# Distribution of the prompt top-k rounds over the VectorE program around the sample digit search and layer-A attention

A Trainium2 kernel in raw Bass, reviewed for correctness before it was run.

## The reference

~~~python
import math
import jax, jax.numpy as jnp
from jax import lax
import numpy as np
D_MODEL = 1024
BATCH = 1
SEQ = 512
DEPTH = 2
DEC_BATCH = 8
DEC_SEQ = 1
PAST_LEN = 1024
PAGE_SIZE = 128
N_HEADS = 16
HEAD_DIM = 64
KV_HEADS_A = 4
KV_HEADS_B = 2
G_A = N_HEADS // KV_HEADS_A
G_B = N_HEADS // KV_HEADS_B
IDX_HEADS = 8
IDX_DIM = 64
TOPK_MAX = 256
WINDOW = 128
Q_BLOCK = 128
N_BUCKETS = 32
MAX_DISTANCE = 128
D_FF = 4 * D_MODEL
ALPHA = (2 * DEPTH) ** 0.25
BETA = (8 * DEPTH) ** -0.25
N_A_LAYERS = (DEPTH + 1) // 2
N_B_LAYERS = DEPTH // 2
LN_EPS = 1e-5
NEG = -1e30
ATTN_SCALE = HEAD_DIM ** -0.5
IDX_SCALE = IDX_HEADS ** -0.5 * IDX_DIM ** -0.5
A_SIZES = [N_HEADS * HEAD_DIM, KV_HEADS_A * HEAD_DIM, KV_HEADS_A * HEAD_DIM, IDX_HEADS * IDX_DIM, IDX_DIM, IDX_HEADS]
A_IN = sum(A_SIZES)
A_SPLIT_POINTS = [int(c) for c in np.cumsum(A_SIZES)[:-1]]
B_SIZES = [N_HEADS * HEAD_DIM, KV_HEADS_B * HEAD_DIM, KV_HEADS_B * HEAD_DIM]
B_IN = sum(B_SIZES)
B_SPLIT_POINTS = [int(c) for c in np.cumsum(B_SIZES)[:-1]]
kernel_name = 'dsa_swa_sink_hybrid_step'
def layer_norm(x, g, b):
    xf = x.astype(jnp.float32)
    mu = jnp.mean(xf, axis=-1, keepdims=True)
    var = jnp.mean(jnp.square(xf - mu), axis=-1, keepdims=True)
    y = (xf - mu) * lax.rsqrt(var + LN_EPS) * g.astype(jnp.float32) + b.astype(jnp.float32)
    return y.astype(x.dtype)
def post_norm(x, sub, g, b):
    return layer_norm(ALPHA * x + sub, g, b)
def squared_relu_mlp(x, w1, w2):
    h = jax.nn.relu(x @ w1)
    return (h * h) @ w2
def t5_bias(table, dist):
    n = jnp.maximum(dist, 0)
    max_exact = N_BUCKETS // 2
    nf = jnp.maximum(n, max_exact).astype(jnp.float32)
    large = max_exact + (jnp.log(nf / max_exact) / math.log(MAX_DISTANCE / max_exact) * (N_BUCKETS - max_exact)).astype(jnp.int32)
    large = jnp.minimum(large, N_BUCKETS - 1)
    bucket = jnp.where(n < max_exact, n, large)
    return table.astype(jnp.float32)[bucket]
def dsa_attend(q, qi, wi, q_pos, idx_keys, gather_kv, topk, table):
    B, Q = q.shape[0], q.shape[1]
    L = idx_keys.shape[1]
    s = jnp.einsum('bqhe,bse->bqhs', qi.astype(jnp.float32), idx_keys.astype(jnp.float32))
    score = jnp.einsum('bqhs,bqh->bqs', jax.nn.relu(s), wi.astype(jnp.float32)) * IDX_SCALE
    admissible = jnp.arange(L, dtype=jnp.int32)[None, :] <= q_pos[:, None]
    score = jnp.where(admissible[None], score, NEG)
    _, idx = lax.top_k(score, topk)
    valid = idx <= q_pos[None, :, None]
    k_sel, v_sel = gather_kv(idx)
    qg = q.reshape(B, Q, KV_HEADS_A, G_A, HEAD_DIM)
    logits = jnp.einsum('bqgrd,bqkgd->bqgrk', qg, k_sel).astype(jnp.float32) * ATTN_SCALE
    bias = t5_bias(table, q_pos[None, :, None] - idx)
    bias = bias.reshape(B, Q, topk, KV_HEADS_A, G_A).transpose(0, 1, 3, 4, 2)
    logits = jnp.where(valid[:, :, None, None, :], logits + bias, NEG)
    p = jax.nn.softmax(logits, axis=-1).astype(v_sel.dtype)
    out = jnp.einsum('bqgrk,bqkgd->bqgrd', p, v_sel)
    return out.reshape(B, Q, N_HEADS * HEAD_DIM)
def a_project(x, w_in, idx_g, idx_b):
    B, S, _ = x.shape
    q, k, v, qi, ki, wi = jnp.split(x @ w_in, A_SPLIT_POINTS, axis=-1)
    q = q.reshape(B, S, N_HEADS, HEAD_DIM)
    k = k.reshape(B, S, KV_HEADS_A, HEAD_DIM)
    v = v.reshape(B, S, KV_HEADS_A, HEAD_DIM)
    qi = qi.reshape(B, S, IDX_HEADS, IDX_DIM)
    ki = layer_norm(ki, idx_g, idx_b)
    return q, k, v, qi, ki, wi
def mixer_a_prompt(x, w_in, w_out, idx_g, idx_b, table):
    B, S, _ = x.shape
    q, k, v, qi, ki, wi = a_project(x, w_in, idx_g, idx_b)
    topk = min(TOPK_MAX, S // 4)
    nb = S // Q_BLOCK
    take = jax.vmap(lambda rows, ids: rows[ids])
    def gather_kv(idx):
        return take(k, idx), take(v, idx)
    def to_blocks(a):
        return a.reshape(B, nb, Q_BLOCK, *a.shape[2:]).swapaxes(0, 1)
    def one_block(args):
        n, qb, qib, wib = args
        q_pos = n * Q_BLOCK + jnp.arange(Q_BLOCK, dtype=jnp.int32)
        return dsa_attend(qb, qib, wib, q_pos, ki, gather_kv, topk, table)
    out = lax.map(one_block, (jnp.arange(nb, dtype=jnp.int32), to_blocks(q), to_blocks(qi), to_blocks(wi)))
    out = out.swapaxes(0, 1).reshape(B, S, N_HEADS * HEAD_DIM)
    return out @ w_out, k, v, ki
def mixer_a_sample(x, layer, cache_k, cache_v, cache_idx_k, page_table, w_in, w_out, idx_g, idx_b, table):
    DB, DS, _ = x.shape
    q, k, v, qi, ki, wi = a_project(x, w_in, idx_g, idx_b)
    past = page_table.shape[1] * PAGE_SIZE
    past_ki = cache_idx_k[layer, page_table].reshape(DB, past, IDX_DIM)
    keys_ki = jnp.concatenate([past_ki, ki.astype(past_ki.dtype)], axis=1)
    topk = min(TOPK_MAX, (past + DS) // 4)
    take = jax.vmap(lambda rows, ids: rows[ids])
    def gather_kv(idx):
        from_past = (idx < past)[..., None, None]
        pi = jnp.minimum(idx, past - 1)
        phys = take(page_table, pi // PAGE_SIZE)
        off = pi % PAGE_SIZE
        ni = jnp.clip(idx - past, 0, DS - 1)
        k_sel = jnp.where(from_past, cache_k[layer, phys, off], take(k, ni).astype(cache_k.dtype))
        v_sel = jnp.where(from_past, cache_v[layer, phys, off], take(v, ni).astype(cache_v.dtype))
        return k_sel, v_sel
    q_pos = past + jnp.arange(DS, dtype=jnp.int32)
    out = dsa_attend(q, qi, wi, q_pos, keys_ki, gather_kv, topk, table)
    return out @ w_out, k, v, ki
def sink_softmax(logits, sink):
    s = jnp.broadcast_to(sink.astype(jnp.float32).reshape(KV_HEADS_B, G_B, 1, 1), logits.shape[:-1] + (1,))
    return jax.nn.softmax(jnp.concatenate([logits, s], axis=-1), axis=-1)[..., :-1]
def b_project(x, w_in):
    B, S, _ = x.shape
    q, k, v = jnp.split(x @ w_in, B_SPLIT_POINTS, axis=-1)
    return (q.reshape(B, S, N_HEADS, HEAD_DIM), k.reshape(B, S, KV_HEADS_B, HEAD_DIM), v.reshape(B, S, KV_HEADS_B, HEAD_DIM))
def mixer_b_prompt(x, w_in, w_out, sink, table):
    B, S, _ = x.shape
    q, k, v = b_project(x, w_in)
    W = WINDOW
    nb = S // W
    qb = q.reshape(B, nb, W, KV_HEADS_B, G_B, HEAD_DIM)
    def band(a):
        ab = a.reshape(B, nb, W, KV_HEADS_B, HEAD_DIM)
        prev = jnp.pad(ab, ((0, 0), (1, 0), (0, 0), (0, 0), (0, 0)))[:, :-1]
        return jnp.concatenate([prev, ab], axis=2)
    keys, vals = band(k), band(v)
    logits = jnp.einsum('bnqgrd,bnkgd->bngrqk', qb, keys).astype(jnp.float32) * ATTN_SCALE
    i = jnp.arange(W, dtype=jnp.int32)
    j = jnp.arange(2 * W, dtype=jnp.int32)
    dist = i[:, None] + W - j[None, :]
    in_window = (dist >= 0) & (dist < WINDOW)
    key_pos = jnp.arange(nb, dtype=jnp.int32)[:, None] * W - W + j[None, :]
    mask = in_window[None] & (key_pos >= 0)[:, None, :]
    bias = t5_bias(table, dist).reshape(W, 2 * W, KV_HEADS_B, G_B).transpose(2, 3, 0, 1)
    logits = jnp.where(mask[None, :, None, None], logits + bias[None, None], NEG)
    p = sink_softmax(logits, sink).astype(vals.dtype)
    out = jnp.einsum('bngrqk,bnkgd->bnqgrd', p, vals).reshape(B, S, N_HEADS * HEAD_DIM)
    wb = min(WINDOW, S)
    return out @ w_out, k[:, S - wb:], v[:, S - wb:]
def mixer_b_sample(x, win_k, win_v, w_in, w_out, sink, table):
    DB, DS, _ = x.shape
    q, k, v = b_project(x, w_in)
    wb = win_k.shape[1]
    keys = jnp.concatenate([win_k, k.astype(win_k.dtype)], axis=1)
    vals = jnp.concatenate([win_v, v.astype(win_v.dtype)], axis=1)
    key_pos = PAST_LEN - wb + jnp.arange(wb + DS, dtype=jnp.int32)
    q_pos = PAST_LEN + jnp.arange(DS, dtype=jnp.int32)
    dist = q_pos[:, None] - key_pos[None, :]
    mask = (dist >= 0) & (dist < WINDOW)
    qg = q.reshape(DB, DS, KV_HEADS_B, G_B, HEAD_DIM)
    logits = jnp.einsum('bqgrd,bkgd->bgrqk', qg, keys).astype(jnp.float32) * ATTN_SCALE
    bias = t5_bias(table, dist).reshape(DS, wb + DS, KV_HEADS_B, G_B).transpose(2, 3, 0, 1)
    logits = jnp.where(mask[None, None, None], logits + bias[None], NEG)
    p = sink_softmax(logits, sink).astype(vals.dtype)
    out = jnp.einsum('bgrqk,bkgd->bqgrd', p, vals).reshape(DB, DS, N_HEADS * HEAD_DIM)
    return out @ w_out, keys[:, -wb:], vals[:, -wb:]
def setup_inputs(seed: int = 0) -> dict:
    key = jax.random.key(seed)
    ks = jax.random.split(key, 24)
    nrm = jax.random.normal
    n_pages = PAST_LEN // PAGE_SIZE
    n_used = DEC_BATCH * n_pages
    n_pool = n_used + n_used // 4
    wb = min(WINDOW, PAST_LEN)
    x_prompt = nrm(ks[0], (BATCH, SEQ, D_MODEL), jnp.float32)
    x_sample = nrm(ks[1], (DEC_BATCH, DEC_SEQ, D_MODEL), jnp.float32)
    cache_k = nrm(ks[2], (N_A_LAYERS, n_pool, PAGE_SIZE, KV_HEADS_A, HEAD_DIM), jnp.float32)
    cache_v = nrm(ks[3], (N_A_LAYERS, n_pool, PAGE_SIZE, KV_HEADS_A, HEAD_DIM), jnp.float32)
    cache_idx_k = nrm(ks[4], (N_A_LAYERS, n_pool, PAGE_SIZE, IDX_DIM), jnp.float32)
    state_win_k = nrm(ks[5], (N_B_LAYERS, DEC_BATCH, wb, KV_HEADS_B, HEAD_DIM), jnp.float32)
    state_win_v = nrm(ks[6], (N_B_LAYERS, DEC_BATCH, wb, KV_HEADS_B, HEAD_DIM), jnp.float32)
    page_table = jax.random.permutation(ks[7], n_pool)[:n_used].reshape(DEC_BATCH, n_pages).astype(jnp.int32)
    rel_bias_table = 0.1 * nrm(ks[8], (N_BUCKETS, N_HEADS), jnp.float32)
    a_col_scale = jnp.concatenate([jnp.ones((A_SIZES[0] + A_SIZES[1],), jnp.float32), jnp.full((A_SIZES[2],), BETA, jnp.float32), jnp.ones((sum(A_SIZES[3:]),), jnp.float32)])
    a_w_in = nrm(ks[9], (N_A_LAYERS, D_MODEL, A_IN), jnp.float32) * D_MODEL ** -0.5 * a_col_scale
    a_w_out = nrm(ks[10], (N_A_LAYERS, N_HEADS * HEAD_DIM, D_MODEL), jnp.float32) * (N_HEADS * HEAD_DIM) ** -0.5 * BETA
    a_idx_ln_g = 1.0 + 0.02 * nrm(ks[11], (N_A_LAYERS, IDX_DIM), jnp.float32)
    a_idx_ln_b = 0.02 * nrm(ks[12], (N_A_LAYERS, IDX_DIM), jnp.float32)
    b_col_scale = jnp.concatenate([jnp.ones((B_SIZES[0] + B_SIZES[1],), jnp.float32), jnp.full((B_SIZES[2],), BETA, jnp.float32)])
    b_w_in = nrm(ks[13], (N_B_LAYERS, D_MODEL, B_IN), jnp.float32) * D_MODEL ** -0.5 * b_col_scale
    b_w_out = nrm(ks[14], (N_B_LAYERS, N_HEADS * HEAD_DIM, D_MODEL), jnp.float32) * (N_HEADS * HEAD_DIM) ** -0.5 * BETA
    b_sink = nrm(ks[15], (N_B_LAYERS, N_HEADS), jnp.float32)
    ln1_g = 1.0 + 0.02 * nrm(ks[16], (DEPTH, D_MODEL), jnp.float32)
    ln1_b = 0.02 * nrm(ks[17], (DEPTH, D_MODEL), jnp.float32)
    ln2_g = 1.0 + 0.02 * nrm(ks[18], (DEPTH, D_MODEL), jnp.float32)
    ln2_b = 0.02 * nrm(ks[19], (DEPTH, D_MODEL), jnp.float32)
    mlp_w1 = nrm(ks[20], (DEPTH, D_MODEL, D_FF), jnp.float32) * D_MODEL ** -0.5 * BETA
    mlp_w2 = nrm(ks[21], (DEPTH, D_FF, D_MODEL), jnp.float32) * D_FF ** -0.5 * BETA
    return {'x_prompt': x_prompt, 'x_sample': x_sample, 'cache_k': cache_k, 'cache_v': cache_v, 'cache_idx_k': cache_idx_k, 'state_win_k': state_win_k, 'state_win_v': state_win_v, 'page_table': page_table, 'rel_bias_table': rel_bias_table, 'a_w_in': a_w_in, 'a_w_out': a_w_out, 'a_idx_ln_g': a_idx_ln_g, 'a_idx_ln_b': a_idx_ln_b, 'b_w_in': b_w_in, 'b_w_out': b_w_out, 'b_sink': b_sink, 'ln1_g': ln1_g, 'ln1_b': ln1_b, 'ln2_g': ln2_g, 'ln2_b': ln2_b, 'mlp_w1': mlp_w1, 'mlp_w2': mlp_w2}
def reference(x_prompt, x_sample, cache_k, cache_v, cache_idx_k, state_win_k, state_win_v, page_table, rel_bias_table, a_w_in, a_w_out, a_idx_ln_g, a_idx_ln_b, b_w_in, b_w_out, b_sink, ln1_g, ln1_b, ln2_g, ln2_b, mlp_w1, mlp_w2):
    B, S, _ = x_prompt.shape
    y_p, y_s = x_prompt, x_sample
    kp, vp, ikp, ks_, vs_, iks = [], [], [], [], [], []
    wkp, wvp, wks, wvs = [], [], [], []
    for i in range(DEPTH):
        j = i // 2
        if i % 2 == 0:
            m_p, k_p, v_p, ik_p = mixer_a_prompt(y_p, a_w_in[j], a_w_out[j], a_idx_ln_g[j], a_idx_ln_b[j], rel_bias_table)
            m_s, k_s, v_s, ik_s = mixer_a_sample(y_s, j, cache_k, cache_v, cache_idx_k, page_table, a_w_in[j], a_w_out[j], a_idx_ln_g[j], a_idx_ln_b[j], rel_bias_table)
            kp.append(k_p.reshape(B, S // PAGE_SIZE, PAGE_SIZE, KV_HEADS_A, HEAD_DIM))
            vp.append(v_p.reshape(B, S // PAGE_SIZE, PAGE_SIZE, KV_HEADS_A, HEAD_DIM))
            ikp.append(ik_p.reshape(B, S // PAGE_SIZE, PAGE_SIZE, IDX_DIM))
            ks_.append(k_s)
            vs_.append(v_s)
            iks.append(ik_s)
        else:
            m_p, wk_p, wv_p = mixer_b_prompt(y_p, b_w_in[j], b_w_out[j], b_sink[j], rel_bias_table)
            m_s, wk_s, wv_s = mixer_b_sample(y_s, state_win_k[j], state_win_v[j], b_w_in[j], b_w_out[j], b_sink[j], rel_bias_table)
            wkp.append(wk_p)
            wvp.append(wv_p)
            wks.append(wk_s)
            wvs.append(wv_s)
        y_p = post_norm(y_p, m_p, ln1_g[i], ln1_b[i])
        y_s = post_norm(y_s, m_s, ln1_g[i], ln1_b[i])
        y_p = post_norm(y_p, squared_relu_mlp(y_p, mlp_w1[i], mlp_w2[i]), ln2_g[i], ln2_b[i])
        y_s = post_norm(y_s, squared_relu_mlp(y_s, mlp_w1[i], mlp_w2[i]), ln2_g[i], ln2_b[i])
    return (y_p, y_s, jnp.stack(kp), jnp.stack(vp), jnp.stack(ikp), jnp.stack(ks_), jnp.stack(vs_), jnp.stack(iks), jnp.stack(wkp), jnp.stack(wvp), jnp.stack(wks), jnp.stack(wvs))
_drawn_inputs = setup_inputs
def setup_inputs(seed=0):
    import zlib
    import numpy as np
    out = dict(_drawn_inputs(seed))
    spreads = {}
    factors = {'rel_bias_table': 8.0, 'a_idx_ln_b': 3.118, 'b_sink': 8.0}
    for name, (base, spread) in spreads.items():
        noise = np.random.default_rng([zlib.crc32(name.encode()), seed]).standard_normal(out[name].shape)
        drawn = base * np.exp(spread * noise) if base else spread * noise
        out[name] = __import__('jax').numpy.asarray(drawn.astype(out[name].dtype))
    for name, factor in factors.items():
        out[name] = (out[name] * factor).astype(out[name].dtype)
    return out
~~~

## The kernel before

This version deadlocked:

~~~text
DeadlockException: Deadlock detected!
simulate(): machine quiescent with 29 timeline(s) still parked — deadlock:
  core 0 I-11759: parked on SemWait { wait: SyncWait { sync_type: semaphore, id: 204, ant_name: Some("pt_mm"), wait_mode: sem_ge_imm, wait_value: Some(13), wait_reg: None }, receive_overhead_ns: 4 }
  core 0 I-1219: parked on SemWait { wait: SyncWait { sync_type: semaphore, id: 153, ant_name: Some("lo_pool"), wait_mode: sem_ge_imm, wait_value: Some(32), wait_reg: None }, receive_overhead_ns: 0 }
  core 0 I-14027: parked on SemWait { wait: SyncWait { sync_type: semaphore, id: 200, ant_name: Some("qk_mm"), wait_mode: sem_ge_imm, wait_value: Some(15), wait_reg: None }, receive_overhead_ns: 11 }
  core 0 I-2573: parked on SemWait { wait: SyncWait { sync_type: semaphore, id: 152, ant_name: Some("hi_done"), wait_mode: sem_ge_imm, wait_value: Some(15), wait_reg: None }, receive_overhead_ns: 35 }
  core 0 I-2574: parked on DeviceAcquire { device: Engine { engine: Pool, component: WAIT_STAGE }, role: OTHER, parts: DeviceParts { mask: 65535, mode: 0 } }
  core 0 I-2575: parked on DeviceAcquire { device: Engine { engine: Pool, component: WAIT_STAGE }, role: OTHER, parts: DeviceParts { mask: 65535, mode: 0 } }
  core 0 I-2576: parked on DeviceAcquire { device: Engine { engine: Pool, component: WAIT_STAGE }, role: OTHER, parts: DeviceParts { mask: 65535, mode: 0 } }
[cut]
~~~

Parts that the change does not touch are left out, as marked.

~~~python
from contextlib import ExitStack
import math
import numpy as np
import concourse.bass as bass
from concourse import mybir
F32 = mybir.dt.float32
F32R = mybir.dt.float32r
I32 = mybir.dt.int32
BF16 = mybir.dt.bfloat16
ALU = mybir.AluOpType
ACT = mybir.ActivationFunctionType
AXX = mybir.AxisListType.X
P = 128
D = 1024
KT = D // P
SEQ, DB = 512, 8
TOK = SEQ + DB
TG = TOK // 2
NH, HD = 16, 64
PAST, PAGE = 1024, 128
NPG = PAST // PAGE
POOL_PAGES = 80
IDXH = 8
TOPK_P, TOPK_S = 128, 256
NB_, MAXD = 32, 128
ALPHA = (2 * 2) ** 0.25
NEG = -1e30
TAKEN = -3.0e38
EPS = 1e-5
QSCALE = HD ** -0.5
ISCALE = IDXH ** -0.5 * HD ** -0.5
QT = SEQ // P
NATW = HD + IDXH + 256
PAIRS = NH // 2
A_IN, A_OUT, MLP0, B_IN, B_OUT, MLP1, U_END = 0, 14, 22, 86, 96, 104, 168
CHUNKS = 4
SKEW, QUART = 768, 32
POOL_LO = (8, 16)
LO_SKIP = POOL_LO[1] - POOL_LO[0]
LO_PIECES = 4
K_ORDER = (0, 2, 4, 6, 1, 3, 5, 7)
KV_PLACE = (9, 10, 7, 8, 0, 1, 2, 3, 4, 5, 6, 12, 13, 11, 14, 9)
PLACES = 15
KV_SPLIT = ((8, 8), (8, 8), (0, 0), (0, 8), (8, 8), (8, 8), (0, 8), (0, 8),
            (4, 6), (4, 6), (4, 6), (4, 6), (8, 8), (4, 6), (4, 6), (4, 6))
V_HALF, V_LATE = (8, 10), (9, 11, 13, 14, 15)
DIGITS, STEPS = 8, 3
STEP = (128.0 / 2048, 8.0 / 2048, 1.0 / 2048)
SLOT_OF = (2, 3, 4, 5, 6, 7, 8, 9, 12, 13, 14)
IDX_SP = 2
FIRST_TILES = {11: (0, 1, 8), 12: (1, 2, 8), 13: (2, 4, 8), 14: (4, 5, 12), 15: (5, 6, 12)}
LAST_SLOTS, FIRST_SLOTS = (2, 3, 0, 1), (4, 5, 2, 3)
STATIC_UNITS = 14
# ... lines 54 to 57 left out
SEVEN = CHUNKS - 1
A11, A12, S4, A22, S3, S1, S2 = range(7)
BANK = {A12: 0, S4: 1, A22: 2, S3: 3, S1: 4, S2: 5, A11: 6}
HOME = (4, 0, 5, 1, 6, 2, 7, 3)
# ... lines 62 to 123 left out
C_ID, C_ONE, C_CAUS, C_WIN, C_WD, C_BLK, C_SAM, C_END = 0, 128, 256, 384, 640, 768, 896, 904
H_SEQ, H_DEC, H_WIN, H_END = 0, 640, 640 + 1025, 640 + 1025 + 128
# ... lines 126 to 141 left out
def digit_steps():
    h = np.tile(np.arange(NH, dtype=np.uint64), DB)
# ... lines 144 to 151 left out
    order = np.tile((PAST + 1 - np.arange(PAST + 1, dtype=np.float32)) / 2048, (P, 1))
    return steps.view(np.float32), order.astype(np.float32)
def program(nc, io):
    with ExitStack() as ctx:
# ... lines 156 to 166 left out
        def sem(name):
            return ctx.enter_context(nc.semaphore(name))
        UQ = place("UQ", [P, 14, TOK])
        YA = place("YA", [P, KT, TOK], at=6 * TOK)
        SEQS = place("SEQS", [16, 640], at=12 * TOK)
        X32 = place("X32", [P, KT, TOK])
        KVX = place("KVX", [P, 2, NPG, 256], at=14 * TOK)
        xw = words[0]
        XH = place("XH", [P, KT, TOK], F32R)
        XL = place("XL", [P, KT, TOK], F32R)
        KVR = [place(f"KVR{n}", [P, NPG, 256], at=xw + n * KT // 2 * TOK) for n in range(4)]
        BT = place("BT", [P, NH, 512], at=xw + 16640)
        KVB = place("KVB", [P, 4, NPG, 256], at=xw + 16640)
        hw = words[0]
        HH = place("HH", [P, KT, TOK], F32R)
        HL = place("HL", [P, KT, TOK], F32R)
        IK = place("IK", [P, 4, 1025], at=hw)
        SR = place("SR", [P, 1025], at=hw + 4104)
        ORD = place("ORD", [P, 1025], at=hw + 4104)
        QB = place("QB", [P, 2176], at=hw + 4104 + 1032)
        PB = place("PB", [P, 3, 1024], at=hw)
        PTB = place("PTB", [P, 2, 1024], at=hw + 3072)
        OV = place("OV", [112, 2, 256], at=hw + 4104 + 1032)
        KVI = place("KVI", [P, 2, NPG, 256], at=hw)
        BT0 = place("BT0", [P, NH, P], at=0)
        MK0 = place("MK0", [P, P], BF16, at=hw + 7472)
        DG = place("DG", [P, P], at=hw + 7344)
        PD = place("PD", [P, 1025], at=hw + 4096)
        KW = BT[:, 0:DB, 0:129]
        PBB = place("PBB", [P, 2, 1024], at=0)
        words[0] = xw + 16640 + NH * 512
        KVW = place("KVW", [P, 2, NPG, 256], at=words[0])
        WHI = place("WHI", [P, 2, KT, P], F32R)
        WLO = place("WLO", [P, 2, KT, P], F32R)
        rw = words[0]
        RL = place("RL", [P, TOK])
        S32 = place("S32", [P, TOK])
        PTD = place("PTD", [P, NPG, P], at=rw)
        WRAW = place("WRAW", [P, 3, KT, P], at=words[0])
        words[0] += 2 * KT * P
        NAT = place("NAT", [P, 5, NATW])
        kw = words[0]
        KID = place("KID", [P, 5, 2, HD])
        KVZ = place("KVZ", [P, NPG, 256], at=kw)
        KIT = place("KIT", [P, TOK])
        DS = place("DS", [P, 1025])
        MSK = place("MSK", [P, 1025], at=rw)
        ww = words[0]
        WN = place("WN", [P, KT, NATW])
        SC = place("SC", [P, 3, 512], at=ww)
        MK12 = place("MK12", [P, 640], BF16, at=ww + 1536)
        MK3 = place("MK3", [P, 512], BF16, at=hw + 7600)
        RS = place("RS", [P, 2, 512], at=ww + 1536)
        VW = place("VW", [P, DB, P], at=ww)
        QBB = place("QBB", [P, DB * 144], at=ww + 1024)
        PTDB = place("PTDB", [P, P], at=ww + 2176)
        PDW = place("PDW", [P, P], at=ww + 2304)
        PBC = place("PBC", [P, 1024], at=kw)
        PTBB = place("PTBB", [P, 1024], at=kw + 1024)
        PTBC = place("PTBC", [P, 1024], at=rw)
        MP = place("MP", [P, TOK], at=ww + 1024)
        SQQ = place("SQQ", [P, 2, TG], at=ww + 1024)
        SQS = place("SQS", [P, TOK], at=ww + 1544)
        SQA = place("SQA", [P, TOK], at=ww + 2064)
        SQB = place("SQB", [P, TOK], at=rw + TOK)
        WQ = place("WQ", [P, 2, KT, P], F32R, at=0)
        WK = place("WK", [P, 2, KT, P], F32R, at=kw)
        WBT = place("WBT", [P, NH, 512], F32R, at=xw + 16640)
        RNH = place("RNH", [P, 8, 4, P], F32R, at=xw + 16640)
        RNL = place("RNL", [P, 8, 4, P], F32R, at=xw + 16640 + 8 * 512)
        HHX = place("HHX", [P, 3, 4, TG], F32R, at=0)
        HLX = place("HLX", [P, 3, 4, TG], F32R, at=14 * TOK)
        SUM1 = place("SUM1", [P, 4, TG], at=20 * TOK)
        SRAW = place("SRAW", [P, 2, 4, P], at=kw)
        SUM56 = place("SUM56", [P, 4, 2, TG], at=kw + 1024)
        HRAW = place("HRAW", [P, 3, TG], at=kw + 1024 + 2080)
        TRAW = place("TRAW", [P, 3, TG], at=kw + 1024 + 2080 + 784)
        CST = place("CST", [P, C_END])
        IDR = place("IDR", [P, P], BF16)
        CH = place("CH", [NB_, H_END - 640])
        CHS = place("CHS", [NB_, 640], at=11 * TOK - 120)
        TAB = place("TAB", [NB_, 16])
        TREP = place("TREP", [NB_, P])
        LNP = place("LNP", [P, 4, 2, KT])
        IGB = place("IGB", [P, 2, HD])
        SNK = place("SNK", [P, NH])
        SND = place("SND", [P, 1])
        WB = place("WB", [P, P])
        HSF = place("HSF", [P, 16])
        TF = place("TF", [P, 4])
        CNT = place("CNT", [P, 1])
        IND = place("IND", [P, 1])
        WD = place("WD", [DB, P])
        PT = place("PT", [1, 64], I32)
        EPSC = place("EPSC", [P, 1])
        TBL = place("TBL", [P, 1])
        KST = place("KST", [P, 5, 6])
        KMV = place("KMV", [P, 5, 2])
        KSD = place("KSD", [P, 5])
        MX8 = place("MX8", [P, 8])
        MX = place("MX", [P, 3, 8])
        NMX = place("NMX", [P, 3, 8])
        SM = place("SM", [P, 3, 8])
        SKE = place("SKE", [P, 3, 8])
        DST = place("DST", [P, 4])
        PNEW = place("PNEW", [DB, P])
        YS = place("YS", [P, TOK], at=rw)
        RSTD = place("RSTD", [P, TOK], at=rw + TOK)
# ... lines 275 to 283 left out
        PS = ctx.enter_context(nc.psum_tensor("PS", [P, 8, 512], F32))
        PSF = PS[:].rearrange("p a b -> p (a b)")
        bskew = nc.dram_tensor("bias_skewed", [QUART, NH, SKEW], F32, kind="Internal").ap()
        bseq = nc.dram_tensor("bias_seq", [16, 640], F32, kind="Internal").ap()
# ... lines 288 to 404 left out
        TB, HSB = TF[:].bitcast(I32), HSF[:].bitcast(I32)
# ... lines 406 to 1516 left out
        def _(dve):
            V = nc.vector
# ... lines 1519 to 1917 left out
                x_low(0, 2)
                even(0, 3)
                variance(1)
                centre(1, 0)
                x_low(0, 3)
                inverse(1)
                norm(1, 0)
                even(1, 0)
                for q in range(1, 4):
                    centre(1, q)
                    norm(1, q)
                    x_low(1, q - 1)
                    even(1, q)
                if not last:
                    low(nxt + 4, 0)
                x_low(1, 3)
                if not last:
                    low(nxt + 5, 1)
            def prompt_attention(tn, sink, between=None, split=None):
                n0 = tn.n0
                def softmax_in(i):
                    t, p, pairs, lo, hi = tn.steps[i]
                    w = (hi - lo) * P
                    dve.wait_ge(qk_mm, n0 + i + 1)
                    if i >= 3:
                        dve.wait_ge(pt_mm, n0 + i - 2)
                    if not sink:
                        dve.wait_ge(toe_in[t], 16 * 4)
                        if t == 1:
                            dve.wait_ge(bt_copy, 1)
                    for j, (e, g, at) in enumerate(tn.heads_at(i)):
                        off = 384 - t * P + lo * P
                        h = b_heads(p + g)[e] if sink else a_heads(p + g)[e]
                        add = BT[:, h, off:off + w] if t or sink else BT0[:, h, :]
                        lg = tn.logits_at(i) + at
                        ins = V.tensor_tensor_reduce(out=tn.pb[i % 3][:, at:at + w],
                                                     in0=PSF[:, lg:lg + w], in1=add,
                                                     scale=1.0, scalar=TAKEN,
                                                     op0=ALU.add, op1=ALU.max,
                                                     accum_out=MX[:, i % 3, j:j + 1])
                    after(ins)
                    mx = MX[:, i % 3, 0:2 * pairs]
                    if sink:
                        sk = SNK[:].rearrange("p (e j) -> p e j", e=2)[:, :, p:p + pairs]
                        mx2 = mx.rearrange("p (e j) -> p e j", e=2)
                        after(V.tensor_tensor(mx2, mx2, sk, ALU.max))
                        V.tensor_tensor(SKE[:, i % 3, 0:2 * pairs].rearrange(
                            "p (e j) -> p e j", e=2), sk, mx2, ALU.subtract)
                    V.tensor_scalar(NMX[:, i % 3, 0:2 * pairs], mx, -1.0, None, ALU.mult
                                    ).then_inc(smx, 1)
                def normalise(i):
                    t, p, pairs, lo, hi = tn.steps[i]
                    sm = SM[:, i % 3, 0:2 * pairs]
                    dve.wait_ge(pexp, n0 + i + 1)
                    if sink:
                        after(V.tensor_tensor(sm, sm, SKE[:, i % 3, 0:2 * pairs], ALU.add))
                    if shared_norm(tn, i):
                        V.reciprocal(sm, sm).then_inc(rcp_done, 1)
                        return
                    after(V.reciprocal(sm, sm))
                    scale_heads(i)
                def scale_heads(i):
                    t, p, pairs, lo, hi = tn.steps[i]
                    heads = tn.heads_at(i)
                    if shared_norm(tn, i):
                        dve.wait_ge(rcp_done, norms_shared(tn, i))
                        heads = heads[:1]
                    for j, (e, g, at) in enumerate(heads):
                        x = tn.pb[i % 3][:, at:at + (hi - lo) * P]
                        ins = V.tensor_scalar(x, x, SM[:, i % 3, j:j + 1], None, ALU.mult)
                    ins.then_inc(pnorm, 1)
                def out_low(i):
                    t, p, pairs, lo, hi = tn.steps[i]
                    dve.wait_ge(o_hi, n0 + i + 1)
                    m, c = slice(p, p + pairs), slice(t * P, (t + 1) * P)
                    V.tensor_tensor(tn.out_lo[:, m, c], PS[:, 6 + i % 2, 0:pairs * P].rearrange(
                        "p (g q) -> p g q", q=P), tn.out_hi[:, m, c].bitcast(F32), ALU.subtract
                        ).then_inc(o_lo, 1)
                softmax_in(0)
                softmax_in(1)
                if between:
                    between(-1)
                for i in range(tn.N + 1):
                    if shared_norm(tn, i):
                        scale_heads(i)
                    elif i < tn.N:
                        normalise(i)
                    if shared_norm(tn, i + 1):
                        normalise(i + 1)
                    if i + 2 < tn.N:
                        softmax_in(i + 2)
                    if split:
                        split(i + 2)
                    if between:
                        between(i)
                    if i >= 2:
                        out_low(i - 2)
                out_low(tn.N - 1)
            V.memset(EPSC[:], EPS).then_inc(own, 1)
            count[0] += 1
            dve.wait_ge(x_hi, 1)
            for q in range(4):
                dve.wait_ge(x_in[q], 32)
            V.tensor_tensor(XL[:], X32[:], XH[:].bitcast(F32), ALU.subtract).then_inc(x_lo, 1)
            for u in range(2):
                low_part(u, u)
            dve.wait_ge(nat_ev, 5)
            dve.wait_ge(cst_in, 16 * 10)
            V.tensor_copy(IDR[:], ident).then_inc(idr_ready, 1)
            V.tensor_tensor(WD[:].rearrange("p (b h) -> p b h", h=IDXH),
                            NAT[0:DB, 4:5, HD:HD + IDXH].broadcast_to([DB, P // IDXH, IDXH]),
                            CST[0:DB, C_WD:C_WD + P].rearrange("p (b h) -> p b h", h=IDXH),
                            ALU.mult).then_inc(wd_ready, 1)
            for t in range(5):
                ins = V.bn_stats(KST[:, t, :], NAT[:, t, 0:HD])
            after(ins)
            for t in range(5):
                ins = V.bn_aggr(KMV[:, t, :], KST[:, t, :])
            ins.then_inc(kstat, 1)
            dve.wait_ge(kstat, 1)
            dve.wait_ge(ksd, 1)
            after(V.reciprocal(KSD[:], KSD[:]))
            z = KID[:, :, 0, :]
            def over_d(ap):
                return ap.rearrange("p (t o) -> p t o", o=1).broadcast_to([P, 5, HD])
            def over_t(ap):
                return ap.rearrange("p (o d) -> p o d", o=1).broadcast_to([P, 5, HD])
            after(V.tensor_tensor(z, NAT[:, :, 0:HD], over_d(KMV[:, :, 0]), ALU.subtract))
            after(V.tensor_tensor(z, z, over_d(KSD[:]), ALU.mult))
            after(V.tensor_tensor(z, z, over_t(IGB[:, 0, :]), ALU.mult))
            after(V.tensor_tensor(z, z, over_t(IGB[:, 1, :]), ALU.add))
            V.tensor_copy(KID[:, :, 1, :], z).then_inc(kid, 1)
            def sample_queries():
                dve.wait_ge(kit_ev, 2)
                dve.wait_ge(idx_in, 16 * NPG * (8 - IDX_SP))
                dve.wait_ge(idx_sp, 16 * NPG * IDX_SP)
                for half in range(2):
                    r = slice(HD * half, HD * half + HD)
                    ins = V.tensor_copy(
                        IK[r, :, 1024:1025],
                        KIT[r, SEQ:TOK].rearrange("p (c s) -> p c s", s=2)[:, :, half:half + 1])
                ins.then_inc(ikn_ready, 1)
                dve.wait_ge(z_qb, 1)
                dve.wait_ge(ev_act, 4)
                qv = QB[:, 0:P].rearrange("p (c x) -> p c x", x=32)
                for half in range(2):
                    for par in range(2):
                        src = UQ[HD * par:HD * par + HD, 0:4, SEQ:TOK].rearrange(
                            "p f (c s) -> p c s f", s=2)
                        ins = V.tensor_copy(qv[HD * half:HD * half + HD, :, 8 * half + par:
                                               8 * half + par + 8:2][:, :, 0:4], src[:, :, half, :])
                ins.then_inc(qib_ready, 1)
            items = [(t, h) for t in range(1, QT) for h in range(IDXH)]
            for u in range(2, 6):
                low_part(u, u % 2)
            def to_mask(sc, mask):
                return V.tensor_scalar(mask, sc, -2.0e38, NEG, ALU.is_gt, ALU.mult)
            for n, (t, h) in enumerate(items):
                if n == 8:
                    low_part(6, 0)
                if n == 16:
                    sample_queries()
                dve.wait_ge(is_relu, n + 1)
                w = (t + 1) * P
                wi = NAT[:, t, HD + h:HD + h + 1]
                if h == 0:
                    ins = V.tensor_scalar(SC[:, t - 1, 0:w], RS[:, n % 2, 0:w], wi, None, ALU.mult)
                else:
                    ins = V.scalar_tensor_tensor(out=SC[:, t - 1, 0:w], in0=RS[:, n % 2, 0:w],
                                                 scalar=wi, in1=SC[:, t - 1, 0:w],
                                                 op0=ALU.mult, op1=ALU.add)
                ins.then_inc(is_acc, 1)
                dve.wait_ge(is_acc, n + 1)
            for t in range(1, QT):
                V.tensor_scalar(SC[:, t - 1, 0:t * P], SC[:, t - 1, 0:t * P], float(ISCALE), None,
                                ALU.mult)
                d = SC[:, t - 1, t * P:(t + 1) * P]
                after(V.scalar_tensor_tensor(out=d, in0=d, scalar=float(ISCALE), in1=caus,
                                             op0=ALU.mult, op1=ALU.add))
            V.tensor_copy(MK0[:], caus).then_inc(top_p, 1)
            left = [(t, i, half) for t in range(1, QT) for i in range(TOPK_P // 8)
                    for half in range(2)]
            def prompt_halves(count):
                for _ in range(min(count, len(left))):
                    t, i, half = left.pop(0)
                    sc = SC[:, t - 1, 0:(t + 1) * P]
                    if half == 0:
                        after(V.max(MX8[:], sc))
                        continue
                    after(V.match_replace(sc, MX8[:], sc, TAKEN))
                    if i == TOPK_P // 8 - 1:
                        to_mask(sc, masks[t]).then_inc(top_p, 1)
            def prompt_rounds(count):
                prompt_halves(2 * count)
            def count_from(src, junk, r, threshold):
                after(V.tensor_scalar(junk, src, threshold, None, ALU.is_ge, ALU.add,
                                      accum_out=CNT[:]))
                V.tensor_scalar(IND[:], CNT[:], TOPK_S - 0.5, None, ALU.is_ge).then_inc(r_ind, 1)
            prompt_rounds(6)
            low_part(7, 1)
            prompt_rounds(3)
            dve.wait_ge(ds_ev, 1)
            for r in range(DIGITS):
                if r:
                    after(V.tensor_tensor(TB[:, 1:2], TB[:, 0:1], HSB[:, r:r + 1], ALU.bitwise_xor))
                count_from(DS[:], MSK[:], r, TF[:, 1:2] if r else HSF[:, 0:1])
                prompt_rounds(1)
                dve.wait_ge(r_dig, r + 1)
                after(V.tensor_copy(TB[:, 2:3], PS[:, 7, r:r + 1]))
                if r == 0:
                    after(V.tensor_scalar(TB[:, 2:3], TB[:, 2:3], 28, None,
                                          ALU.logical_shift_left))
                    after(V.tensor_scalar(TB[:, 3:4], TB[:, 2:3], 31, 1, ALU.arith_shift_right,
                                          ALU.logical_shift_right))
                    after(V.scalar_tensor_tensor(out=TB[:, 0:1], in0=TB[:, 3:4], scalar=-1,
                                                 in1=TB[:, 2:3], op0=ALU.bitwise_xor,
                                                 op1=ALU.bitwise_xor))
                else:
                    after(V.scalar_tensor_tensor(out=TB[:, 0:1], in0=TB[:, 2:3],
                                                 scalar=28 - 4 * r, in1=TB[:, 0:1],
                                                 op0=ALU.logical_shift_left,
                                                 op1=ALU.bitwise_xor))
            dve.wait_ge(ord_in, 16)
            after(V.scalar_tensor_tensor(out=MSK[:], in0=DS[:], scalar=TF[:, 0:1], in1=ORD[:],
                                         op0=ALU.is_equal, op1=ALU.mult))
            after(V.scalar_tensor_tensor(out=MSK[:], in0=DS[:], scalar=TF[:, 0:1], in1=MSK[:],
                                         op0=ALU.is_gt, op1=ALU.add))
            for i in range(STEPS):
                r = DIGITS + i
                if i:
                    after(V.tensor_tensor(TF[:, 1:2], TF[:, 0:1], HSF[:, r:r + 1], ALU.add))
                count_from(MSK[:], DS[:], r, TF[:, 1:2] if i else HSF[:, r:r + 1])
                prompt_rounds(1 if i else 2)
                dve.wait_ge(r_dig, r + 1)
                if i:
                    after(V.scalar_tensor_tensor(out=TF[:, 0:1], in0=PS[:, 7, r:r + 1],
                                                 scalar=STEP[i], in1=TF[:, 0:1], op0=ALU.mult,
                                                 op1=ALU.add))
                else:
                    after(V.tensor_scalar(TF[:, 0:1], PS[:, 7, r:r + 1], STEP[0], None, ALU.mult))
            V.tensor_scalar(MSK[:], MSK[:], TF[:, 0:1], NEG, ALU.is_lt, ALU.mult
                            ).then_inc(mask_done, 1)
            dve.wait_ge(mask_done, 1)
            prompt_rounds(5)
            dve.wait_ge(z_qb, 2)
            qv = QB[:].rearrange("p (b x) -> p b x", x=272)
            def queries(j0, j1):
                for gp in range(2):
                    for e in range(2):
                        r = slice(HD * e, HD * e + HD)
                        k0, k1 = max(j0 - 4 * gp, 0), min(j1 - 4 * gp, 4)
                        if k0 < k1:
                            o = gp * 136 + 4 * e
                            src = UQ[r, 6 + 4 * gp + k0:6 + 4 * gp + k1, SEQ:TOK].rearrange(
                                "p j b -> p b j")
                            ins = V.tensor_copy(qv[r, :, o + k0:o + k1], src)
                return ins
            dve.wait_ge(ev_act, 10)
            queries(0, 4).then_inc(qb_ready, 1)
            dve.wait_ge(ev_act, A_OUT - 1)
            queries(4, 7)
            dve.wait_ge(ev_act, A_OUT)
            queries(7, 8).then_inc(qb_ready, 1)
            prompt_rounds(5)
            def sample_max(n, logits, sink):
                dve.wait_ge(dl_mm, n)
                if n == 1:
                    after(V.tensor_tensor_reduce(out=PD[:], in0=logits, in1=MSK[:], scale=1.0,
                                                 scalar=TAKEN, op0=ALU.add, op1=ALU.max,
                                                 accum_out=DST[:, 0:1]))
                else:
                    after(V.tensor_reduce(DST[:, 0:1], logits, AXX, ALU.max))
                if sink:
                    after(V.tensor_tensor(DST[:, 0:1], DST[:, 0:1], SND[:], ALU.max))
                V.tensor_scalar(DST[:, 1:2], DST[:, 0:1], -1.0, None, ALU.mult).then_inc(d_mx, 1)
            def sample_normalise(n, probs, sink):
                dve.wait_ge(d_exp, n)
                if sink:
                    after(V.tensor_tensor(DST[:, 2:3], DST[:, 2:3], DST[:, 3:4], ALU.add))
                after(V.reciprocal(DST[:, 2:3], DST[:, 2:3]))
                V.tensor_scalar(probs, probs, DST[:, 2:3], None, ALU.mult).then_inc(d_p, 1)
            sample_max(1, PSF[:, 2048:2048 + 1025], False)
            prompt_rounds(1)
            sample_normalise(1, PD[:], False)
            dve.wait_ge(d_p, 1)
            V.tensor_scalar(DG[:], ident, PD[:, 1024:1025], None, ALU.mult).then_inc(dg_done, 1)
            def sample_a(i):
                if i == -1:
                    prompt_rounds(7)
                elif i >= 2:
                    prompt_halves(2 if 6 <= i < 12 else 1)
                if i == 1:
                    dve.wait_ge(do_hi, 1)
                    for gp in range(2):
                        for e in range(2):
                            r = slice(HD * e, HD * e + HD)
                            src = PS[r, 7, :].rearrange("p (q g s y) -> p g y q s", q=2, g=2,
                                                        s=4)
                            m, h = slice(4 * gp, 4 * gp + 4), 8 * gp + 4 * e
                            def turned(ap):
                                return ap.rearrange("p m (q s) -> p m q s", q=2)
                            ins = V.tensor_tensor(turned(XL[r, m, SEQ:TOK]),
                                                  src[:, gp, h:h + 4, :, :],
                                                  turned(XH[r, m, SEQ:TOK].bitcast(F32)),
                                                  ALU.subtract)
                    ins.then_inc(do_lo, 1)
            prompt_attention(turns_a, False, sample_a)
            last_units(0, A_OUT, 0, True, MLP0)
            mlp(1, MLP0, 8, B_IN)
            dve.wait_ge(bwin, NH)
            def next_low(j):
                if j % 2 == 0 and j <= 10 or j == 17:
                    low_part(B_IN + 5 + min(j, 12) // 2, (min(j, 12) // 2 + 1) % 2)
            qbv = QBB[:].rearrange("p (b x) -> p b x", x=144)
            def sample_b(i):
                if i == 2:
                    V.memset(QBB[:], 0.0).then_inc(z_qb, 1)
                if i == 4:
                    dve.wait_ge(win_in, 32)
                    V.tensor_copy(KW[:, :, P:P + 1],
                                  UQ[:, 4, SEQ:TOK].rearrange("p (b o) -> p b o", o=1))
                if i == 9:
                    dve.wait_ge(ev_act, A_OUT + 10)
                    dve.wait_ge(z_qb, 3)
                    for e in range(2):
                        r = slice(HD * e, HD * e + HD)
                        ins = V.tensor_copy(qbv[r, :, 8 * e:8 * e + 8],
                                            UQ[r, 6:14, SEQ:TOK].rearrange("p j b -> p b j"))
                    ins.then_inc(qb_ready, 1)
                if i == 10:
                    sample_max(2, PS[:, 1, 0:P], True)
                if i == 11:
                    sample_normalise(2, PDW[:], True)
                if i == 15:
                    dve.wait_ge(do_hi, 2)
                    for e in range(2):
                        r = slice(HD * e, HD * e + HD)
                        src = PS[r, 1, P:2 * P].rearrange("p (b j) -> p j b", b=DB)
                        ins = V.tensor_tensor(HL[r, :, SEQ:TOK], src[:, 8 * e:8 * e + 8, :],
                                              HH[r, :, SEQ:TOK].bitcast(F32), ALU.subtract)
                    ins.then_inc(do_lo, 1)
            prompt_attention(turns_b, True, sample_b, next_low)
            last_units(2, B_OUT, 72, True, MLP1)
            dve.wait_ge(outs, 16 * 9)
            mlp(3, MLP1, 80, U_END)
def w_unit_list(w, cols):
    k = w.shape[0]
    u = w[:, np.concatenate(cols)].reshape(k // P, P, len(cols), P)
    return u.transpose(2, 1, 0, 3).reshape(len(cols), P, (k // P) * P)
def kernel(**inputs):
    import concourse.bacc as bacc
    from concourse.bass_utils import run_bass_kernel_spmd
    a = {k: np.asarray(v) for k, v in inputs.items()}
    ar = np.arange
    hcols = lambda h: ar(HD * h, HD * h + HD)
    wa, wb = a["a_w_in"][0], a["b_w_in"][0]
    q_a = [np.concatenate([hcols(h) for h in a_heads(p)]) for p in range(PAIRS)]
    q_b = [np.concatenate([hcols(h) for h in b_heads(p)]) for p in range(PAIRS)]
    o_k, o_v, o_qi, o_ki, o_wi = 1024, 1280, 1536, 2048, 2112
    tiles = lambda o, n: [ar(o + P * i, o + P * i + P) for i in range(n)]
    parts = [w_unit_list(wa, tiles(o_qi, 4) + tiles(o_k, 2) + q_a),
             w_unit_list(a["a_w_out"][0][np.concatenate(q_a)], tiles(0, 8))]
    def mlp_units(l):
        w1, w2 = a["mlp_w1"][l], a["mlp_w2"][l]
        out = []
        for c in range(CHUNKS):
            out.append(w_unit_list(w1, tiles(D * c, 8)))
            rows = tiles(0, 8)
            if c < SEVEN:
                rows = [rows[HOME.index(k)] for k in range(KT)]
            out.append(w_unit_list(w2[D * c:D * c + D][np.concatenate(rows)], tiles(0, 8)))
        return out
    parts += mlp_units(0)
    parts += [w_unit_list(wb, tiles(1024, 2) + q_b),
              w_unit_list(a["b_w_out"][0][np.concatenate(q_b)], tiles(0, 8))]
    parts += mlp_units(1) + [np.zeros((2, P, D), np.float32)]
    x = np.concatenate([a["x_prompt"][0], a["x_sample"][:, 0]], axis=0)
    cst, csth = constants()
    hst, order = digit_steps()
    ck = a["cache_k"][0].reshape(POOL_PAGES, PAGE, 2, P).transpose(0, 3, 2, 1)
    lnp = np.stack([np.stack([a[n][l].reshape(KT, P).T for n in (f"ln{i}_g", f"ln{i}_b")], 1)
                    for l in range(2) for i in (1, 2)], 1)
    arrays = {
        "xT": x.T.reshape(KT, P, TOK).transpose(1, 0, 2),
        "wn": wa[:, np.concatenate([ar(o_ki, o_ki + 72), ar(o_v, o_v + 256)])]
        .reshape(KT, P, NATW).transpose(1, 0, 2),
        "wall": np.concatenate(parts),
        "cacheK": ck.reshape(POOL_PAGES, P, 256),
        "cacheV": a["cache_v"][0].reshape(POOL_PAGES, P, 256),
        "cacheI": a["cache_idx_k"][0].transpose(0, 2, 1),
        "pt": a["page_table"].reshape(1, 64),
        "table": a["rel_bias_table"],
        "trep": np.tile(a["rel_bias_table"], (1, DB)),
        "lnp": lnp,
        "igb": np.broadcast_to(np.stack([a["a_idx_ln_g"][0], a["a_idx_ln_b"][0]]), (P, 2, HD)),
        "snk": np.broadcast_to(a["b_sink"], (P, NH)),
        "snd": np.tile(a["b_sink"][0], DB).reshape(P, 1),
        "swk": a["state_win_k"][0].reshape(DB, P, P).transpose(2, 0, 1),
        "swv": a["state_win_v"][0].reshape(DB, P, P),
        "cst": cst,
        "csth": csth,
# ... lines 2319 to 2326 left out
    for n, v in arrays.items():
        feeds[n] = np.ascontiguousarray(v)
        io[n] = nc.dram_tensor(n, v.shape, mybir.dt.from_np(v.dtype), kind="ExternalInput").ap()
    for n, s in out_shapes.items():
        io[n] = nc.dram_tensor(n, s, F32, kind="ExternalOutput").ap()
# ... lines 2332 to 2344 left out
~~~

## The change

The prompt top-128 selection runs as 16 max/match_replace rounds for each of three query tiles. The rounds are spread through VectorE's program so that they fill its waits on the sample threshold search and on prompt attention. This version does four rounds instead of three before the wait on `ds_ev`, so that the last tile's mask is ready when TensorE reaches that tile. Everything after that keeps its place.

~~~diff
--- before.py
+++ after.py
@@ -2114,9 +2114,9 @@
                                       accum_out=CNT[:]))
                 V.tensor_scalar(IND[:], CNT[:], TOPK_S - 0.5, None, ALU.is_ge).then_inc(r_ind, 1)
             prompt_rounds(6)
             low_part(7, 1)
-            prompt_rounds(3)
+            prompt_rounds(4)
             dve.wait_ge(ds_ev, 1)
             for r in range(DIGITS):
                 if r:
                     after(V.tensor_tensor(TB[:, 1:2], TB[:, 0:1], HSB[:, r:r + 1], ALU.bitwise_xor))
~~~

## The check

The check is the build for the chip, then a run in the instruction-level simulator with its race detector on. The run must end, and the outputs must be finite and agree with the reference within bounds. The ways it can end:

A. it passes
B. a data race: two accesses to the same memory (SBUF, PSUM or DRAM) that nothing orders, a PSUM bank conflict among them
C. a semaphore race: a wait that different increments can meet, or an increment or clear that is not ordered with a wait and can change what the wait sees
D. deadlock or hang: instructions wait on each other for ever, whether the build finds the cycle, the simulator stops, or the run times out
E. NaN or inf turns up in an output or on the way
F. wrong values: finite, but they differ from the reference by more than the check allows
G. a read of memory that was never written or still holds another tile's data, or an access out of bounds
H. the build refuses the kernel: no space, an operand or instruction that the hardware rules do not allow, or a check of the builder such as low-precision accumulation
I. the chip stops the program with an error

## The review, before the run

**Work to be done.** `left` holds 3 tiles × 16 rounds × 2 halves = 96 halves, in tile order. `top_p` is 1 after MK0. It becomes 2, 3 and 4 after halves 32, 64 and 96.

**Where the halves are spent.**
- Rounds before attention: 6 + 3 + 8 (digits) + 2+1+1 (steps) + 5 + 5 + 1 = 31 in the old version.
- `sample_a(-1)` adds 7, giving 38 plus one round. Itemised: 6+3+8+4+5+5+1+7 = 39 rounds, or 78 halves.
- `sample_a(i)` adds one half for each of i = 2..5 (4) and two for each of i = 6..11 (12).
- So 94 halves are done after `between(11)` in the old version, and 96 in the new one.

**When the last mask is needed.** `PB` gives 1024 columns per step. Tile widths of 128, 256, 384 and 512 then suggest 2 + 4 + 8 + 8 = 22 steps, so tile 3 starts at step 14. VectorE calls `softmax_in(14)` in iteration 12, after `between(11)`, and it waits `qk_mm >= n0 + 15`.

The old report has a timeline parked on exactly `qk_mm >= 15`. TensorE presumably waits there for `top_p` 4, and VectorE would do the last two halves only in `between(12)` and `between(13)`. The other parked waits (`pt_mm` 13, `hi_done` 15, `lo_pool` 32) fit as consequences. With 96 halves the mask is written in `between(11)`, before the wait. The fit is exact, with no spare half.

**Earlier masks.** Mask 1 is finished at half 32, now in digit trip r = 5 instead of r = 6. Mask 2 is finished at half 64, now in the `prompt_rounds(5)` after `queries`, formerly after `sample_max(1)`. Both are earlier, so no wait on them can starve.

**Ordering lost by the earlier `top_p`.** A reader of `top_p >= 3` could formerly infer that `sample_max(1)` had read PSUM banks 4 to 6. Mask 2 is first used at step 6. By then TensorE must have transposed earlier steps, which needs `pnorm`, and VectorE increments `pnorm` only after `sample_max(1)`. The order still holds through that chain, as far as the omitted TensorE code follows the pipeline that the waits show.

**Buffers.**
- MX8 and SC: only VectorE touches them in the rounds, and `after(V.max(...))` and `after(V.match_replace(...))` order each pair. The extra round touches neither DS, MSK, CNT nor TF, so running it before `dve.wait_ge(ds_ev, 1)` is safe.
- MK12 (ww+1536..1856) lies over RS. All RS reads end in the `is_acc` loop before the first round. SC ends at ww+1536, so there is no overlap.
- MK3 (hw+7600..7856) clears QB (to 7312), DG (to 7472) and MK0 (to 7536). It lies under HL, which the shown code writes only after layer-A attention.

**End of the list.** `min(count, len(left))` makes the later `sample_a` calls do nothing. No increment is added or lost, and `top_p` ends at 4.

**Numerics.** The same 16 rounds run per tile on the same scores, so the selected set does not change.

**Least trust.** The omitted TensorE code decides at which step `top_p >= 4` is required. If it asked one step earlier, VectorE would stop in `softmax_in(13)` with 94 halves. The old run reached the wait for 15 with 92 halves done at `softmax_in(13)`, so TensorE had passed step 13 without mask 3. The remaining risk is a fault after step 14 that the old stop concealed.

Chances: A 0.82, B 0.05, C 0.02, D 0.06, E 0.01, F 0.02, G 0.01, H 0.01, I 0.00.

Forecast: A

## The result

The version passed the check. It also gave the right result on a Trainium2 chip.

## Why

**What the two runs decide.** The earlier version stopped in a deadlock and this one ends with right values. They differ by one round, in `prompt_rounds(4)`. Apart from what `after` does (its body is omitted), a round increments no semaphore except through `to_mask(sc, masks[t]).then_inc(top_p, 1)`. The cure should therefore come from where the `top_p` increments fall in VectorE's order.

**The halves.** `left` has 3 × 16 × 2 = 96 entries, and `top_p` reaches 4 only at half 96.
- Before attention the old version did 6+3+8+4+5+5+1 = 32 rounds. `sample_a(-1)` added 7, making 39 rounds, or 78 halves.
- `prompt_halves(2 if 6 <= i < 12 else 1)` then adds 4 halves for i = 2 to 5 and 12 for i = 6 to 11.
- After `between(11)` the old version stood at 94 and the new one stands at 96.

**Waiter and holder in code order.** In trip 12 of the loop in `prompt_attention`, `softmax_in(i + 2)` comes first and waits `qk_mm >= n0 + 15`. `between(i)` comes after it. In the old version the last two halves were in `between(12)` and `between(13)`, both behind that wait.

VectorE thus waits for the fifteenth `qk_mm` increment, and the increment of `top_p` to 4 stands later in its own program. If TensorE waits for `top_p` 4 before that matmul group, neither side can move.

The report shows a timeline parked on `qk_mm` 15. If layer B's `n0` (not printed) counts on from layer A's steps, as the shared `qk_mm` suggests, the value is too low for layer B and the stop lies in layer A. In the new version half 96 falls in `between(11)`, ahead of the wait.

**Masks 1 and 2 were not the cause.** In the old order mask 2 was complete at round 32, before `prompt_attention` began. Only mask 3 was outstanding.

**MX8 across split rounds.** In the trips that do one half, `V.max` and `V.match_replace` of one round fall in different trips. MX8 survives because softmax uses MX, a separate tensor. `after(V.max(MX8[:], sc))` and `after(V.match_replace(sc, MX8[:], sc, TAKEN))` order the pair.

**The extra round's place.** It stands before `dve.wait_ge(ds_ev, 1)` and touches only SC and MX8 (mask 1 is completed later, in the digit loop). DS, MSK, CNT and TF are left alone, so the digit search computes the same values.

**Mask storage.** MK12 shares words with RS, but every read of RS ends in the loop that waits `is_acc`, before the first round. MK3 starts at hw + 7600, above MK0, which ends at hw + 7536.

**Numerics.** Each tile still gets 16 rounds on the same scores. `min(count, len(left))` turns the later calls into nothing, so no increment is lost or doubled.

**Slips that would bring the stop back (not run).**
- One added half instead of a round leaves 95 after `between(11)`. The `match_replace` and the mask then fall behind the wait.
- Placing the extra round in `sample_a` at i = 12 or later has the same effect.
- Another attention step ordering that brought tile 3 forward by one step would need the mask before `softmax_in(13)`. The new version then holds only 94 halves.

**Not settled.** TensorE's wait on `top_p` is not printed, and the list of parked timelines is cut. How `pt_mm` 13, `hi_done` 15 and `lo_pool` 32 follow from the stop was not traced. No run moved the round elsewhere.

## On a chip

On the chip a VectorE instruction can read stale data from the one before it when no semaphore stands between them, as the Trainium skill's "VectorE: DVE Perf Modes" states. The printed rounds use `after(...)` for this, though its body is omitted. The run on a chip gave the right result; other timings are not run.

## The review in hindsight

The forecast was right. The deciding step was counting halves up to `between(11)` and setting that against `softmax_in(14)`: "The fit is exact, with no spare half." Checking `softmax_in(13)` at 92 halves then showed that the old run had got past the step before without mask 3, so one round was enough for this wait.

There is one arithmetic flaw. "6 + 3 + 8 (digits) + 2+1+1 (steps) + 5 + 5 + 1 = 31" adds up to 32, and "38 plus one round" patches the slip. The itemised 39 rounds and 78 halves that follow are correct, and the verdict rests on those.

The sentence that the other parked waits "fit as consequences" was asserted without a trace. The 22 steps were inferred from the width of PB, and the review marked that with "suggest".

## What to carry to other kernels

When background work is dealt out in pieces along an engine's program, count the pieces finished before each wait. Compare that count with what the other engine needs before it can satisfy the wait. The piece that makes the final increment must stand ahead of the wait in code order, and being somewhere in the same loop is not enough. Where the margin is zero, as here, recount after any change to the number of pieces or the order of the steps.
